# A change to a kernel

A Trainium2 kernel in raw Bass. Each change is traced through the code before it is run; then its result is given, and at the end why.

## The inputs

From the reference program:

~~~python
D_MODEL = 2048
BATCH = 1
SEQ = 256
DEPTH = 1
HEAD_DIM = 128
N_MIX_HEADS = D_MODEL // HEAD_DIM
A_HEADS = N_MIX_HEADS // 4
B_HEADS = (N_MIX_HEADS - A_HEADS) // 2
C_HEADS = N_MIX_HEADS - A_HEADS - B_HEADS
A_DK = HEAD_DIM
A_DV = HEAD_DIM
A_W = A_HEADS * A_DK
B_W = B_HEADS * HEAD_DIM
C_W = C_HEADS * HEAD_DIM
MIX_W = A_W + B_W + C_W
IN_SPLITS = [A_W, A_W, A_W, A_W, B_W, B_W, B_W, B_HEADS, C_W, C_W, C_W]
IN_COLS = sum(IN_SPLITS)
A_CHUNK = 64
B_Q_BLOCK = 128
C_BLOCK = 256
C_TOPK = 3
C_Q_BLOCK = 64
D_FF = 5632
CONV_W = 3
PLE_DIM = 256
EPS = 1e-6
TINY = 1e-30
NEG = -1e30
MIX_WIDTH = D_MODEL
BLOCK = 128
SWA_HEADS = 16
SWA_KV_HEADS = 2
SWA_HEAD_DIM = 64
SWA_GROUP = SWA_HEADS // SWA_KV_HEADS
WINDOW = 128
REL_BUCKETS = 32
REL_MAX_DIST = 128
MLA_HEADS = 8
MLA_Q_RANK = 384
MLA_KV_RANK = 128
MLA_NOPE_DIM = 128
MLA_ROPE_DIM = 64
MLA_V_DIM = 128
MLA_QK_DIM = MLA_NOPE_DIM + MLA_ROPE_DIM
ROPE_THETA = 10000.0
D_FF_2 = 4 * D_MODEL
OFF_SWA_Q = 0
def setup_inputs(seed=0):
    out = dict(first_inputs(seed))
    for name, value in second_inputs(seed + 1).items():
        if name != "x":
            out[name + "_2"] = value
    return out
def setup_inputs(seed=0):
    import zlib
    import numpy as np
    out = dict(_drawn_inputs(seed))
    spreads = {}
    factors = {'attn_norm': 3.946,
     'fox_bf': 4.395,
     'hgrn_onorm': 8.0,
     'fox_qnorm': 8.0,
     'fox_knorm': 8.0,
     'moba_qnorm': 8.0,
     'moba_knorm': 8.0,
     'ffn_norm': 4.233,
     'conv_b': 8.0,
     'ple_norm': 64.0,
     'b_mod_2': 5.096,
     'attn_norm_g_2': 8.0,
     'swa_sinks_2': 200.0,
     'rel_bias_2': 12.301,
     'mla_q_norm_g_2': 31.587,
     'mla_kv_norm_g_2': 38.469,
     'mlp_norm_g_2': 22.836,
     'final_norm_g_2': 21.845}
    for name, (base, spread) in spreads.items():
        noise = np.random.default_rng([zlib.crc32(name.encode()), seed]).standard_normal(out[name].shape)
        drawn = base * np.exp(spread * noise) if base else spread * noise
        out[name] = __import__('jax').numpy.asarray(drawn.astype(out[name].dtype))
    for name, factor in factors.items():
        out[name] = (out[name] * factor).astype(out[name].dtype)
    return out
~~~

## The kernel

This version passes the check below. Parts that the changes do not touch are left out, as marked.

~~~python
from contextlib import ExitStack
import numpy as np
import concourse.bass as bass
from concourse import mybir
F32 = mybir.dt.float32
F32R = mybir.dt.float32r
ACT = mybir.ActivationFunctionType
ALU = mybir.AluOpType
AX = mybir.AxisListType
P = 128
T = 256
DM = 2048
KB = DM // P
# ... lines 14 to 18 left out
D_FF = 5632
# ... lines 20 to 27 left out
CH = 8
NC1 = D_FF // (CH * P)
CH_LAST = D_FF // P - CH * NC1
# ... lines 31 to 37 left out
KEY_HALVES = (0, 0, 1, 0, 1, 0, 1, 0, 1, 0)
# ... lines 39 to 63 left out
        before = dict(self.n)
# ... lines 65 to 77 left out
HA = timed((H_EXP, "exp_nf"), (H_EXP, "lb_exp"), (H_LN, "ln"), (H_SIGQ, "sig_q"), (H_V + 1, "vtok"),
           *[(H_LV + H_STEP * n + 1, f"exp{m}") for n, m in enumerate(LVL + [128])], (H_GATE, "sig_g"),
           (H_END, "at01"), (H_END + 1, "sq"), (H_END + 2, "rms"))
# ... lines 81 to 85 left out
def build(nc, a):
    ctx = ExitStack()
    with ctx:
        base = [16512]
        def at(name, shape, off_kb, dt=F32):
            return nc.alloc_sbuf_tensor_at(name, shape, dt, offset=base[0] + int(off_kb * 1024))
        def sem(name):
            return ctx.enter_context(nc.semaphore(name))
# ... lines 94 to 101 left out
        mix = at("mix", [P, KB, T], 128)
# ... lines 103 to 115 left out
        ones = at("ones", [P, P], 181.5)
# ... lines 117 to 128 left out
        sq = at("sq", [P, 2, 4, T], T0)
# ... lines 130 to 136 left out
        sqs = at("sqs", [P, 4, T], T0 + 15)
# ... lines 138 to 163 left out
        hs = at("hs", [P, CH, 2, T], 148, F32R)
        hs2 = [at("hs2a", [P, CH, 2, T], 64, F32R), at("hs2b", [P, CH, 2, T], 128, F32R)]
# ... lines 166 to 168 left out
        px = at("px", [P, 2, 2, T], 148 + 2 * CH_LAST, F32R)
# ... lines 170 to 173 left out
        PS = [ctx.enter_context(nc.psum_tensor(f"ps{i}", [P, 512], F32)) for i in range(8)]
        rel_dram = nc.dram_tensor("rel_rows", [SWA_H, 384], F32, kind="Internal").ap()
        c_dram = nc.dram_tensor("c_silu", [KB, P], F32, kind="Internal").ap()
        s_raw = [sem(f"raw_loaded{i}") for i in range(RAW)]
        s_round, s_split, s_used, s_evac = map(sem, ("hi_rounded", "lo_ready", "half_used", "block_taken"))
        s_modl = [sem(f"mod_loaded{i}") for i in range(MOD_SLOTS)]
        s_modu, s_mod = sem("mod_used"), sem("mod_ready")
        s_dch = sem("dve_chain")
        s_par, s_p, s_c, s_hm, s_cs, s_cact = map(sem, (
            "params_loaded", "p_loaded", "c_loaded", "hmask_loaded", "cossin_loaded", "c_exp_ready"))
        s_crow, s_cw, s_cb = map(sem, ("c_silu_ready", "c_silu_written", "c_spread"))
        s_x = [sem(f"x_loaded{g}") for g in range(4)]
# ... lines 186 to 191 stand in the diff
        s_ch, s_cl = sem("latent_hi_ready"), sem("latent_pair_ready")
        s_sq, s_sqh, s_sqs, s_ssq, s_rms, s_yn, s_yh, s_xs = map(sem, (
            "squares_ready", "squares_halved", "squares_added", "square_sums", "rms_ready", "normed",
            "x_hi_ready", "x_pair_ready"))
        s_ha, s_hv, s_hp = map(sem, ("hgrn_act", "hgrn_dve", "hgrn_pe"))
        s_hsq, s_hss, s_hrms, s_hr, s_hb, s_hn, s_qk = map(sem, (
            "head_squares", "head_square_sums", "head_rms", "head_rstd", "head_rstd_spread",
            "head_normed", "qk_ready"))
        s_vT, s_vt, s_fa, s_fv = map(sem, ("v_transposed", "v_tokens", "gate_act", "gate_dve"))
        s_sc, s_lg, s_nm, s_ex, s_pr, s_tr, s_pt, s_pv, s_oe = map(sem, (
            "scores_ready", "scores_taken", "neg_max_ready", "exp_ready", "probs_ready",
            "probs_transposed", "probsT_copied", "pv_ready", "out_taken"))
        s_rl, s_rp, s_rr, s_rw, s_rb = map(sem, (
            "rel_loaded", "rel_rows_psum", "rel_rows_sbuf", "rel_rows_written", "bias_loaded"))
        s_pm, s_kvr = map(sem, ("rope_swapped", "rope_done"))
        s_conv, s_gel, s_hy, s_hh, s_h = map(sem, ("conv_ready", "gelu_ready", "h_ready", "h_hi_ready", "h_pair_ready"))
        s_ps, s_pled = map(sem, ("ple_sigmoid", "ple_added"))
        s_lsq, s_rcol, s_rrow, s_yx = map(sem, ("last_squares", "root_by_token", "root_spread", "x_weighted"))
        s_fin, s_out = map(sem, ("final_ready", "out_stored"))
# ... lines 211 to 217 left out
        for name, nu, nb in (("A", U_A, 16), ("B", U_B, 19), ("C", U_C, 18), ("out", U_OUT, 16), ("outb", U_OUT, 16),
# ... lines 219 to 221 left out
                             ("out2", U_OUT, 16), ("out2b", U_OUT, 16), ("ffn2", U_FFN2, NC2 * (CH + KB))):
# ... lines 223 to 229 left out
        N_ATTN, N_FFN, N_PLE, N_ATTN2, N_MLP2, N_FINAL = range(6)
        XS = {}
        n = 0
        for name, k in (("attn", 16), ("mix", 16), ("ffn", 16), ("p", 2), ("ple", 16), ("attn2", 16),
                        ("mix2", 16), ("mlp2", 16), ("mlp2n", 16)):
            XS[name] = n
            n += k
        RSTD = {n: rstd_a if n == N_ATTN else rstd_b if n == N_ATTN2 else rstd for n in range(6)}
        def gemm_blocks(kind, h):
            if kind == "full":
                return [(0, [(t, 8 * h + t) for t in range(8)], h == 0, h == 1)]
            if kind == "eight":
                return [(h, [(t, t) for t in range(8)], True, True)]
            if kind == "quad":
                return [(2 * h + b, [(4 * b + k, k) for k in range(4)], True, True) for b in range(2)]
            raise ValueError(kind)
        NBLK = {"full": 1, "eight": 2, "quad": 4}
        XPAIR = [xs[:, k, :, :] for k in range(KB)]
# ... lines 248 to 251 left out
        XLAT = [xlat[:, k, :, :] for k in range(4)]
        XMIX = {"out": [xm[:, k, :, :] for k in range(KB // 2)] + XPAIR[8:16], "out2": XPAIR[8:16] + XPAIR[0:8]}
        SCALED = {"B": U_A, "C": U_A + U_B, "out": U_A + U_B + U_C,
                  "pleg": U_A + U_B + U_C + 2 * (D_FF // P)}
# ... lines 256 to 262 stand in the diff
        FOX_V, FOX_J, MOBA_N = 8, 13, 2 * U_C - 8
        MOBA_V = {30: 0, 34: 1}
        MIX_AT = 29
        MOBA_J = 1
# ... lines 267 to 273 stand in the diff
        normed_in = lambda u: share(KB, u, 3, 14)
        LATE_MODS = 18
        POOL_MODS = NMOD - LATE_MODS
# ... lines 277 to 289 left out
        def fox_job(h):
            sel = ident[0:B_H, h:h + 1]
            return dict(scores=lambda t: [(sec[:, S0 + h, qt(t)], sec[:, S0 + B_H + h, 0:keys(t)]),
                                          (sel.to_broadcast([B_H, P]), fnp[:, 1, 0:keys(t)])],
                        bias=causal, scale=1.0, slope=None, sink=None, row=lambda t: fqt[:, B_H * t + h:B_H * t + h + 1],
                        v=[vt[:, q, h * P:(h + 1) * P] for q in range(2)], rows=slice(0, P), out=mix[:, A_H + h, :])
        def moba_job(h):
            return dict(scores=lambda t: [(sec[:, S1 + h, qt(t)], sec[:, S1 + C_H + h, 0:keys(t)])],
                        bias=dist, scale=None, slope=SLOPES[h], sink=None,
                        v=[vt[:, q, h * P:(h + 1) * P] for q in range(2)], rows=slice(0, P), out=mix[:, A_H + B_H + h, :])
# ... lines 300 to 302 left out
        FIRST_KEY = KEY_HALVES.index(1)
# ... lines 304 to 308 left out
        def swa_job(h):
            r = slice(SWA_D * (h % 2), SWA_D * (h % 2) + SWA_D)
            kv = h % SWA_KV
            return dict(scores=lambda t: [(sec2[r, SWA_Q[h // 2], qt(t)], sec2[r, SWA_K, 0:keys(t)])],
                        bias=tbias[:, h, ::-1], scale=SWA_D ** -0.5, slope=None, sink=col("sink", h),
                        v=[vt[:, 0, q * P + kv * SWA_D:q * P + (kv + 1) * SWA_D] for q in range(2)],
                        rows=r, out=mix[r, h // 2, :])
        def mla_job(h):
            r = slice(MLA_R * (h % 2), MLA_R * (h % 2) + MLA_R)
            return dict(scores=lambda t: [(lat[:, QN + h, qt(t)], lat[:, KN + h, 0:keys(t)]),
                                          (lat[r, QR + h // 2, qt(t)], sec2[r, KR, 0:keys(t)])],
                        bias=causal, scale=(MLA_N + MLA_R) ** -0.5, slope=None, sink=None,
                        v=[vt[:, q, h * P:(h + 1) * P] for q in range(2)], rows=slice(0, P), out=mix[:, 8 + h, :])
        @block.sync
        def _(sp):
# ... lines 324 to 336 left out
            for dst, src in ((ident[:, :], a["ident"]), (dist[:, :], a["dist"]), (causal[:, :], a["causal"])):
                sp.dma_start(dst, src).then_inc(s_const, 16)
# ... lines 339 to 355 left out
        def _(pool):
# ... lines 357 to 374 left out
            pool.wait_ge(s_xs, XS["p"] + 2)
# ... lines 376 to 380 left out
            pool.wait_ge(s_rw, 16)
            pool.wait_ge(s_used, 2 * FIRST["in2"][0])
            for g in range(4):
# ... lines 384 to 390 stand in the diff
        @block.tensor
        def _(pe):
            c = Counts(pe, h=0, b=0, hp=0)
            def unit(kind, src, xwait=None, between=None, joined=False):
                for half in range(2):
                    if between:
                        between(half)
                    hh, b = c.n["h"], c.n["b"]
                    pe.wait_ge(s_split, c.val("h", hh + 1))
                    hi, lo = wh[:, hh % HS, :], wl[:, hh % HS, :]
                    for bi, tiles, first, last in gemm_blocks(kind, half):
                        if first and b + bi >= 4:
                            pe.wait_ge(s_evac, c.val("b", b + bi - 3))
                        out = PS[(b + bi) % 4]
                        for n, (t, k) in enumerate(tiles):
                            if xwait is not None and (half == 0 or kind == "full"):
                                pe.wait_ge(s_xs, xwait + k + 1)
                            w = slice(t * P, (t + 1) * P)
                            s, e = first and n == 0, last and n == len(tiles) - 1
                            xh, xl, pair = src[k][:, 0, :], src[k][:, 1, :], src[k].rearrange("p a t -> p (a t)")
                            if joined:
                                N = xh.shape[-1]
                                nc.tensor.matmul(out[:, 0:N], hi[:, w], xh, start=s, stop=False)
                                nc.tensor.matmul(out[:, 0:N], hi[:, w], xl, start=False, stop=False)
                                m = nc.tensor.matmul(out[:, 0:N], lo[:, w], xh, start=False, stop=e)
                            elif e and not s:
                                nc.tensor.matmul(out[:, 0:T], lo[:, w], xh, start=False, stop=False)
                                m = nc.tensor.matmul(out[:, :], hi[:, w], pair, start=False, stop=True)
                            else:
                                nc.tensor.matmul(out[:, :], hi[:, w], pair, start=s, stop=e)
                                m = nc.tensor.matmul(out[:, 0:T], lo[:, w], xh, start=False,
                                                     stop=e, skip_group_check=e)
# ... lines 423 to 434 stand in the diff
                    for j in (2 * i - 2, 2 * i - 1):
                        pe.wait_ge(s_hsq, 6 * m + j + 1)
                        for q in range(2):
# ... lines 438 to 494 left out
            def hgrn(i):
# ... lines 496 to 514 left out
                if i == H_END + 2:
                    pe.wait_ge(s_ha, HA["sq"])
# ... lines 517 to 525 left out
            def first_blocks():
                for h in range(2 * FIRST_BLOCKS):
                    q, t = divmod(h, FIRST_BLOCKS)
                    for g in ENTRY_SUMS.get(h, ()):
                        square_sums(N_ATTN, g)
# ... lines 531 to 534 left out
                    for g in range(2):
                        low = []
                        for k in range(4 * g, 4 * g + 4):
                            pair = XPAIR[8 * q + k]
                            if t == 0:
                                pe.wait_ge(s_xs, XS["attn"] + 8 * q + k + 1)
                            last = q == 1 and k == 7
                            high = lambda: nc.tensor.matmul(PS[t][:, :], hi[:, k * P:(k + 1) * P],
                                                            pair.rearrange("p a t -> p (a t)"),
                                                            start=q == 0 and k == 0, stop=last)
                            if last:
                                nc.tensor.matmul(PS[t][:, 0:T], lo[:, k * P:(k + 1) * P], pair[:, 0, :], start=False, stop=False)
# ... lines 547 to 551 left out
                            else:
                                m = nc.tensor.matmul(PS[t][:, 0:T], lo[:, k * P:(k + 1) * P], pair[:, 0, :], start=False, stop=False)
# ... lines 554 to 559 left out
                c.n["b"] += FIRST_BLOCKS
            pe.wait_ge(s_ones, 2)
            first_blocks()
            for u in range(FIRST_BLOCKS, U_A):
                unit("full", XPAIR, between=lambda q: hgrn(2 * u + q))
            for u in range(U_A, U_A + U_B):
                unit("full", XPAIR, between=lambda q: hgrn(2 * u + q))
# ... lines 567 to 594 left out
            for u in range(U_C):
                unit("full", XPAIR, between=lambda q: fox(2 * u + q))
            def moba(i):
                if i == 1:
                    pe.wait_ge(s_scl, SCALED["out"])
                    pe.wait_ge(s_vt, 4)
                    moba_v(2)
                for j in moba_steps(i):
# ... lines 603 to 615 stand in the diff
                for _ in range(KB // 2):
                    unit("eight", hpairs(buf))
            def ups(src, n=CH, name=None, late_sums=None, joined=False):
# ... lines 619 to 626 stand in the diff
                ups(XFFN)
                down(hs)
                ups(XFFN)
            ups(XFFN, CH_LAST)
            down(hs)
            ups(XFFN, CH_LAST)
            pe.wait_ge(s_xs, XS["p"] + 2)
# ... lines 634 to 645 left out
                            m = nc.tensor.matmul(out, lo, XP[k][:, 0, :], start=False, stop=k == 1)
                m.then_inc(s_used, 1)
                c.n["h"] += 1
                c.n["b"] += 2
# ... lines 650 to 668 stand in the diff
                    for t in range(2):
                        m = nc.tensor.transpose(PS[7][:, qt(t)], sec2[:, SWA_V, qt(t)], ident[:, :])
                    m.then_inc(s_vT, 1)
                if i == LAT + 1:
                    pe.wait_ge(s_hsq, 13)
                    pe.wait_ge(s_oe, J_SWA + SWA_EARLY - JOB_LAG)
                    for k in range(3):
                        m = nc.tensor.matmul(PS[7][:, 0:T], ones[:, :], hsq4[:, k, :], start=k == 0, stop=k == 2)
                    m.then_inc(s_hss, 1)
                    nc.tensor.matmul(PS[7][:, T:2 * T], ones[:, :], hsq4[:, 3, :], start=True, stop=True).then_inc(s_hss, 1)
# ... lines 679 to 687 left out
            for u in range(U_IN2):
                unit("full", XD, XS["attn2"] if u == 0 else None, lambda q: swa(2 * u + q), True)
            pe.wait_ge(s_cl, 3)
            for n in range(2 * (U_UQ + U_UKV)):
# ... lines 692 to 705 left out
                src = XLAT[3:4] if KEY_HALVES[n] else XLAT[0:3]
                for q in range(nb):
                    pe.wait_ge(s_evac, b + q - 3)
                    for r in range(2):
                        out = PS[(b + q) % 4][:, r * T:(r + 1) * T]
                        for k, pair in enumerate(src):
                            t = (2 * q + r) * len(src) + k
                            hi, lo = wh[:, hh % HS, t * P:(t + 1) * P], wl[:, hh % HS, t * P:(t + 1) * P]
                            nc.tensor.matmul(out, hi, pair[:, 0, :], start=k == 0, stop=False)
                            nc.tensor.matmul(out, hi, pair[:, 1, :], start=False, stop=False)
                            m = nc.tensor.matmul(out, lo, pair[:, 0, :], start=False, stop=k == len(src) - 1)
# ... lines 717 to 719 left out
            def mla(i):
                if i == 0:
                    pe.wait_ge(s_evac, FIRST["out2"][1])
                    pe.wait_ge(s_oe, J_MLA)
                if i < MLA_H // 2:
                    v_transposes(7, lat[:, VN:VN + MLA_H, :], i)
                for j in mla_steps(i):
# ... lines 727 to 733 stand in the diff
            pe.wait_ge(s_xs, XS["mlp2n"] + KB)
            for _ in range(NC2 // 2 - 1):
                for q in range(2):
                    down(hs2[q])
                    ups(XPAIR)
            down(hs2[0])
            c.n["hp"] += CH
            pe.wait_ge(s_h, c.n["hp"])
            def token_sums(src, first, last):
# ... lines 743 to 761 stand in the diff
            m.then_inc(s_rrow, 1)
        @block.scalar
        def _(act):
            c = Counts(act, h=0, b=0, t=0, g=0, y=0, k=0)
            def rnd(h):
                if h < 2 * UNITS:
# ... lines 768 to 770 left out
                    elif h == 2:
                        act.wait_ge(s_w2, 16)
                    elif h in (1, 3):
                        act.wait_ge(s_raw[u], 16)
                    elif h % 2 == 0:
# ... lines 776 to 781 left out
            def step(after=None, between=None, first=None, late=None):
                for q in range(2):
# ... lines 784 to 791 left out
                    if between:
                        between(q)
# ... lines 794 to 807 left out
            def latent_take(n):
                b, q = FIRST["uq"][1] + sum(LATENT_BANKS[:n]), LATENT_BANKS[n] - 1
                act.wait_ge(s_used, c.n["h"])
# ... lines 811 to 818 stand in the diff
                if r == 0 and 0 <= g < 3:
                    ready(g)
                    squares(n, g)
# ... lines 822 to 828 stand in the diff
                    nc.scalar.activation(XOF[name][k][:, 0, 0:T], x[:, k, :], ACT.Copy, scale=GAIN[name][:, k:k + 1]
                                         ).then_inc(s_yh, 1)
            def shift_hi(n, shift):
# ... lines 832 to 846 left out
            def head_norm(m, s0, i):
                if 0 <= i < 3:
                    for j in (2 * i, 2 * i + 1):
                        if j >= 2:
                            act.wait_ge(s_hss, 6 * m + j - 1)
                        nc.scalar.activation(hsq[:, j % 2, :], sec[:, s0 + 2 * j:s0 + 2 * j + 2, :]
                                             .rearrange("p a t -> p (a t)"), ACT.Square).then_inc(s_hsq, 1)
# ... lines 854 to 885 left out
            nc.scalar.activation(small[:, 36:37], ones[:, 0:1], ACT.Copy)
# ... lines 887 to 906 left out
            def hgrn(i):
# ... lines 908 to 936 left out
                if i == H_END + 1:
                    act.wait_ge(s_hp, HP["o"])
                    for g in range(2):
                        m = nc.scalar.activation(kq[:, 2 * g:2 * g + 2, :].rearrange("p a t -> p (a t)"),
                                                 PS[6 + g][:, :], ACT.Square)
# ... lines 942 to 946 left out
            for i in range(2 * FIRST_BLOCKS):
                if i > FIRST_BLOCKS:
# ... lines 949 to 952 left out
            for u in range(FIRST_BLOCKS, U_A):
                step(between=lambda q: hgrn(2 * u + q), first=low_half_a)
            for u in range(U_A, U_A + U_B):
                step(between=lambda q: hgrn(2 * u + q), first=low_half_a)
# ... lines 957 to 986 left out
            def moba(i):
# ... lines 988 to 997 left out
            def eights(phase, jobs_done, between, n, into_next, mixed, begin=None):
                for u in range(U_OUT):
                    step(between=lambda q: between(2 * u + q))
                act.wait_ge(s_oe, jobs_done)
                b = FIRST[phase][1] + KB
                def second(i):
                    if i:
                        act.wait_ge(s_evac, b + i)
                        hi_x(into_next, [i - 1])
                    early_squares(n, i, SQ_EIGHT, 4, lambda g: act.wait_ge(s_evac, b + 4 * g + 4))
                act.wait_ge(s_xs, XS[mixed] + 16)
                if begin:
                    begin()
                for u in range(U_OUT):
                    step(between=lambda q: second(2 * u + q))
                act.wait_ge(s_evac, b + KB)
                hi_x(into_next, [KB - 1])
                root_table()
                squares(n, 3)
# ... lines 1017 to 1059 left out
            for _ in range(NC1 - 1):
                c.n["k"] += 1
                gates(first=low_half, after=lambda: h_hi(hs, CH - 1))
                downs(lambda: tap(CH - 1), lambda: gelu(CH - 1))
                ups(hs)
            c.n["k"] += 1
            gates(CH_LAST, low_half, lambda: h_hi(hs, CH - 1))
            downs(lambda: tap(CH_LAST - 1), lambda: gelu(CH_LAST - 1))
            ups(hs, CH_LAST, last=hi_p)
            def proj_take(n):
                act.wait_ge(s_used, c.n["h"])
                act.wait_ge(s_evac, FIRST["plep"][1] + 2 * n)
                for q in range(2):
                    nc.scalar.activation(mix[:, 4 * n + 2 * q:4 * n + 2 * q + 2, :].rearrange("p a t -> p (a t)"),
                                         PS[(FIRST["plep"][1] + 2 * n + q) % 4][:, :], ACT.Copy).then_inc(s_evac, 1)
            low_half()
            for n in range(2 * U_PLEP):
# ... lines 1077 to 1079 left out
                if n == 0:
                    h_hi(hs, CH_LAST - 1)
# ... lines 1082 to 1084 left out
            def last_down(i):
# ... lines 1086 to 1088 left out
                early_squares(N_PLE, i, SQ_QUAD, 2, lambda g: act.wait_ge(s_evac, b + 4 * g + 4))
            for u in range(KB // 4):
                step(between=lambda q: last_down(2 * u + q))
            act.wait_ge(s_evac, b + KB)
            hi_x("ple", (KB - 2, KB - 1))
            squares(N_PLE, 3)
# ... lines 1095 to 1109 left out
            for j in range(U_PLEG):
                step((lambda: sigmoid(j - 1)) if j > 2 else (lambda: root(N_PLE)) if j == 2 else None,
                     lambda q: ((shifted(j) if q else None), rel_rows(2 * j + q),
                                early_squares(N_ATTN2, 2 * j + q, SQ_PLE, 8, lambda g: act.wait_ge(s_pled, 4 * g + 4))),
# ... lines 1114 to 1120 left out
            def swa(i):
# ... lines 1122 to 1134 left out
                for j in swa_steps(i):
                    job_step(J_SWA, swa_job, SWA_H, j)
                    k, r = divmod(j - JOB_LAG, 2)
                    if r and k >= 0:
                        act.wait_ge(s_oe, J_SWA + 2 * k + 2)
                        his("in2", XMIX["out2"][k:], [mix[:, k, :]])
                if i == LAT - 1:
                    act.wait_ge(s_evac, FIRST["in2"][1] + CKV + 1)
                    nc.scalar.activation(hsq4[:, :, :], sec2[:, CQ:CQ + 4, :], ACT.Square).then_inc(s_hsq, 1)
            for u in range(U_IN2):
                step((lambda: squares(N_ATTN2, 3), root_table, lambda: root(N_ATTN2))[u] if u < 3 else lambda: in2_bias(u - 1),
# ... lines 1146 to 1155 left out
            def mla(i):
# ... lines 1157 to 1160 left out
                for h in out_taken(mla_steps, i):
                    act.wait_ge(s_oe, J_MLA + h + 1)
                    his("out2", XMIX["out2"][8 + h:], [mix[:, 8 + h, :]])
            eights("out2", J_END, mla, N_MLP2, "mlp2", "mix2", lambda: shift_hi(1, SH2))
# ... lines 1165 to 1170 left out
            def relu2(n):
# ... lines 1172 to 1177 left out
                nc.scalar.activation(yf[:, y % 2, :], u, ACT.Square).then_inc(s_hy, 1)
                h_hi(hs2[n // CH], n % CH)
            for n in range(2 * CH):
                step((lambda: root(N_MLP2)) if n == 2 else (lambda: relu2(n - 1)) if n > 2 else None,
                     late=(lambda: (relu2(0), relu2(1))) if n == 2 else lambda: hi_normed(normed_in(n)))
            def ffn2_body(first):
                downs2(first)
                ups2(hs2[0])
                downs2(lambda: h_hi(hs2[0], CH - 1))
                ups2(hs2[1])
            ffn2_body(lambda: relu2(2 * CH - 1))
            for _ in range(NC2 // 2 - 2):
                ffn2_body(lambda: h_hi(hs2[1], CH - 1))
            downs2(lambda: h_hi(hs2[1], CH - 1))
            def weighted(k):
# ... lines 1193 to 1200 stand in the diff
                    weighted(i - 1)
                early_squares(N_FINAL, i, SQ_EIGHT, 4, lambda g: act.wait_ge(s_evac, FIRST["end"][1] - KB + 4 * g + 4))
            act.wait_ge(s_used, 2 * (UNITS - KB // 2))
            for u in range(KB // 2):
# ... lines 1205 to 1211 stand in the diff
        @block.vector
        def _(dve):
            c = Counts(dve, h=0, b=0, c=0, m=0, g=0, y=0, l=0, t=0, k=0)
# ... lines 1215 to 1240 left out
            def take(dst):
                nc.vector.tensor_reduce(dst, bank()[:, :].rearrange("p (a t) -> p t a", a=2), AX.X, ALU.add
                                        ).then_inc(s_evac, 1)
            def take_scaled(dst, tmps, by):
# ... lines 1245 to 1247 left out
                nc.vector.tensor_tensor(tmp, bank()[:, 0:T], tmp, ALU.add).then_inc(s_evac, 1)
# ... lines 1249 to 1254 left out
            def add_joined(ks):
                for k in ks:
                    nc.vector.tensor_tensor(x[:, k, :], bank()[:, 0:T], x[:, k, :], ALU.add).then_inc(s_evac, 1)
                dve.wait_ge(s_evac, c.n["b"])
            def add_blocks(ks, gate=None):
                bs = [bank() for _ in ks]
                for q in range(2):
                    ins = []
                    for k, b in zip(ks, bs):
                        if gate is None:
                            ins.append(nc.vector.tensor_tensor(x[:, k, :], b[:, q * T:(q + 1) * T], x[:, k, :], ALU.add))
                        else:
                            ins.append(nc.vector.scalar_tensor_tensor(x[:, k, :], b[:, q * T:(q + 1) * T],
                                                                      gate[:, k:k + 1], x[:, k, :], ALU.mult, ALU.add))
# ... lines 1269 to 1273 left out
            def mods(n):
                for j in range(n):
                    m = c.n["m"]
                    dve.wait_ge(s_modl[m % 2], 16 * (m // 2 + 1))
                    nc.vector.tensor_tensor_reduce(out=modraw[:, m % 2, :], in0=modraw[:, m % 2, :],
                                                   in1=cb[:, (m % 2) * 1024:(m % 2 + 1) * 1024],
                                                   scale=1.0, scalar=0.0, op0=ALU.mult, op1=ALU.add,
                                                   accum_out=modp[:, m:m + 1]).then_inc(s_modu, 1)
                    c.n["m"] += 1
            def fulls(n, ev, nmod=lambda j: 0, between=lambda i: None, late=0, jobs=lambda i: None):
                for j in range(n):
                    half((lambda: ev(j - 1)) if j > late else None, after=lambda: between(2 * j), pre=lambda: jobs(2 * j))
                    half((lambda: [ev(k) for k in range(late)]) if late and j == late else None,
                         after=lambda: (between(2 * j + 1), mods(nmod(j))), pre=lambda: jobs(2 * j + 1))
                tail(lambda: ev(n - 1))
            def eights(phase, jobs_done, between, jobs, n, into_next, gate=None, begin=None):
                def second(i):
                    if i == 1 and begin:
                        begin()
                    if i:
                        lo_x(into_next, [i - 1])
                    early_adds(n, i, SQ_EIGHT + 1, 4)
                for part in range(2):
                    if part:
                        dve.wait_ge(s_oe, jobs_done)
                    for i in range(2 * U_OUT):
                        half((lambda: add_blocks([i - 1], gate)) if i else None,
                             after=lambda: (second(i) if part else between(i)), pre=None if part else lambda: jobs(i))
                    tail(lambda: add_blocks([KB - 1], gate))
                lo_x(into_next, [KB - 1])
                square_adds(n, 3)
            def lo_x(name, ks):
                for k in ks:
                    dve.wait_ge(s_yh, XS[name] + k + 1)
# ... lines 1308 to 1318 left out
            def lo(ready, pair, src, shift=None):
                dve.wait_ge(s_yh, ready + 1)
                hi = pair[:, 0, :].bitcast(F32)
                if shift is None:
                    m = nc.vector.tensor_tensor(pair[:, 1, :], src, hi, ALU.subtract)
                else:
# ... lines 1325 to 1337 stand in the diff
                    square_adds(n, g)
            def normed(ks):
                for k in ks:
                    if k >= 4:
                        dve.wait_ge(s_xs, XS["mlp2n"] + k - 3)
                    nc.vector.scalar_tensor_tensor(yn[:, k % 4, :], x[:, k, :], GAIN["mlp2"][:, k:k + 1], rstd[:, 0:T],
                                                   ALU.mult, ALU.mult).then_inc(s_yn, 1)
            def normed_lo(ks):
                for k in ks:
                    lo(XS["mlp2n"] + k, XPAIR[k], yn[:, k % 4, :], SH2[:, k:k + 1])
# ... lines 1348 to 1361 left out
            def job_step(j0, make, n, j):
                if j < n:
# ... lines 1364 to 1367 left out
                    for t in range(2):
                        s, b = PS[4 + J % 2][:, part(t)], d["bias"][:, T - keys(t):T]
                        if "row" in d:
                            m = nc.vector.scalar_tensor_tensor(prob[:, J % 3, part(t)], s, d["row"](t), b, ALU.add, ALU.add)
                        elif d["slope"] is None:
                            m = nc.vector.scalar_tensor_tensor(prob[:, J % 3, part(t)], s, d["scale"], b, ALU.mult, ALU.add)
                        else:
                            m = nc.vector.scalar_tensor_tensor(prob[:, J % 3, part(t)], b, d["slope"], s, ALU.mult, ALU.add)
# ... lines 1376 to 1384 left out
                if 0 < j <= n:
                    d, J = make(j - 1), j0 + j - 1
                    dve.wait_ge(s_ex, J + 1)
                    if d["sink"] is not None:
                        link(nc.vector.tensor_tensor(stat(J, 1), stat(J, 1), stat(J, 2), ALU.add))
# ... lines 1390 to 1394 left out
            nc.vector.memset(ones[:, :], 1.0).then_inc(s_ones, 1)
# ... lines 1396 to 1408 left out
            def entry(i):
# ... lines 1410 to 1413 left out
                if i == 5:
                    dve.wait_ge(s_cact, 1)
                    link(nc.vector.tensor_scalar(cexp[:, :], cexp[:, :], 1.0, None, ALU.add))
# ... lines 1417 to 1424 left out
            def decays(k):
# ... lines 1426 to 1435 left out
                mask = hmask[:, 0 if prev == 0 else 1 + LVL.index(prev), :].unsqueeze(1).to_broadcast([P, A_H, P])
# ... lines 1437 to 1448 left out
            mixf = mix[:, 0:4, :].rearrange("p h t -> p (h t)")
            def hgrn(i):
                k, r = divmod(i - H_LV, H_STEP)
                if i == H_EXP:
# ... lines 1453 to 1457 left out
                    link(nc.vector.tensor_scalar(oml, lbc, -1.0, 1.0, ALU.mult, ALU.add))
                    link(nc.vector.tensor_scalar(kk[:, :, :], kq[:, :, :], 1.0 / TINY, None, ALU.min))
                    link(nc.vector.tensor_scalar(kq[:, :, :], kk[:, :, :], 1.0, None, ALU.add))
                if i in H_REC:
                    n = 2 * H_REC.index(i)
                    link(nc.vector.reciprocal(kq[:, n:n + 2, :], kq[:, n:n + 2, :]))
                if i == H_KEY:
                    link(*[nc.vector.scalar_tensor_tensor(kk[:, h, :], kk[:, h, :], oml[:, h:h + 1], kq[:, h, :],
                                                          ALU.mult, ALU.mult) for h in range(A_H)])
                    link(*[nc.vector.tensor_scalar(kq[:, h, :], kq[:, h, :], oml[:, h:h + 1], lbc[:, h:h + 1],
                                                   ALU.mult, ALU.add) for h in range(A_H)])
# ... lines 1469 to 1471 left out
                if i == H_SCAN:
                    dve.wait_ge(s_ha, HA["ln"])
                    nc.vector.tensor_tensor(f4, f4, kq[:, :, :], ALU.add).then_inc(s_hv, 1)
# ... lines 1475 to 1534 left out
            def fox(i):
                head_norm(0, S0, gsc[:, 0:1], cols("fk"), i)
                if i == FOX_V:
                    nc.vector.tensor_scalar(z, z, cols("bf")[0:B_H, :], None, ALU.add).then_inc(s_fv, 1)
                if i == FOX_V + 2:
                    dve.wait_ge(s_fa, 2)
                    link(nc.vector.tensor_scalar(z, z, 0.0, None, ALU.min))
                    nc.vector.tensor_scalar(gtmp[:, :], gtmp[:, :], 1.0, None, ALU.add).then_inc(s_fv, 1)
# ... lines 1543 to 1562 left out
            def moba(i):
# ... lines 1564 to 1575 left out
            def conv(j):
# ... lines 1577 to 1580 left out
                nc.vector.scalar_tensor_tensor(cv[:, q, :], hg[:, q, 0:T], w(0), cv[:, q, :], ALU.mult, ALU.add).then_inc(s_conv, 1)
# ... lines 1582 to 1623 left out
            def lo_p():
                for k in range(2):
                    dve.wait_ge(s_yh, XS["p"] + k + 1)
# ... lines 1627 to 1659 left out
            def ple_add(j):
                dve.wait_ge(s_ps, j + 1)
                link(nc.vector.tensor_tensor(up[:, j % 2, :], yf[:, j % 2, :], mix[:, j, :], ALU.mult))
                nc.vector.tensor_tensor(x[:, j, :], x[:, j, :], up[:, j % 2, :], ALU.add).then_inc(s_pled, 1)
# ... lines 1664 to 1743 left out
            def rope(r):
                if 0 <= r < len(ROPE):
# ... lines 1746 to 1753 left out
                    nc.vector.tensor_tensor(b, rtmp[:, 0, :], rtmp[:, 1, :], ALU.add).then_inc(s_kvr, 1)
# ... lines 1755 to 1764 left out
            def mla(i):
# ... lines 1766 to 1768 left out
            dve.wait_ge(s_evac, FIRST["out2"][1])
# ... lines 1770 to 1813 left out
            dve.wait_ge(s_rms, N_FINAL + 1)
# ... lines 1815 to 1832 left out
    at = [0]
# ... lines 1834 to 1948 left out
~~~

## The check

Each version is built for the chip and then run in the instruction-level simulator with its race detector on. The run must end, and the outputs must be finite and agree with the reference within bounds. A version can fail by a data race, a semaphore race, a deadlock, NaN or inf, wrong values, a read of memory that it has not written, or a refusal by the build. The simulator fills memory that was never written with NaN and refuses most reads of bytes that still belong to an earlier tile. The race detector takes semaphore waits and drains, with what follows from them, as order. Queue order serves between TensorE's matmuls and transposes, except in the row-tile case below; on another engine it does not order a compute instruction's write after an earlier compute instruction's read, whatever the distance. It also counts as data races, when nothing orders them, two engines on one PSUM bank and 32-partition quadrant, reads included; two matmuls from different row tiles of one tiling mode into one bank and quadrant; and two Pool instructions in which different Q7 cores both read or both write the same 16 partitions, the cores being counted from each operand's start partition. A wait on an engine's compute instruction covers its earlier compute instructions. Most reads of SBUF or PSUM bytes last written under another tensor's name are refused, padding included.

## Change 1, to the kernel above

~~~diff
--- before.py
+++ after.py
@@ -186,6 +186,7 @@
         s_w0, s_const = sem("first_half_loaded"), sem("constants_loaded")
         s_hc, s_scl, s_tap = sem("low_half_copied"), sem("block_scaled"), sem("last_tap_ready")
         s_ones = sem("ones_ready")
+        s_sqr = sem("squares_merged")
         s_w2 = sem("third_half_loaded")
         s_pick, s_fT, s_fq = sem("selectors_ready"), sem("gate_sums_transposed"), sem("gate_sums_by_query")
         s_sh = sem("shift_split")
@@ -256,7 +257,7 @@
         SCALED["in2"] = SCALED["pleg"] + U_PLEG
         SCALED["ffn2"] = SCALED["in2"] + U_IN2
         hpairs = lambda buf, n=CH: [buf[:, j, :, :] for j in range(n)]
-        FIRST_BLOCKS, ENTRY_SUMS = 4, {5: (0, 1), 6: (2,), 7: (3,)}
+        FIRST_BLOCKS, ENTRY_SUMS = 4, {6: (0,), 7: (1,)}
         MOD_UNIT = 5
         JOB_LAG = 3
         LEVELS = LVL + [128]
@@ -267,7 +268,8 @@
         REL_AT, VT_AT, LAT, SWA_EARLY, SWA_J = 24, 8, 19, 6, 8
         MLA_J = 2
         SQ_EIGHT, SQ_QUAD, SQ_PLE = 5, 3, 10
-        SUM_EIGHT, SUM_QUAD, SUM_PLE = (9, 13), (7,), (14, 22, 30)
+        SUM_PLE = 30
+        summed_to = lambda n, i: sqs[:, 2 * (n % 2) + i, :]
         def share(n, i, first, end):
             i, m = i - first, end - first
             return range(n * i // m, n * (i + 1) // m) if 0 <= i < m else ()
@@ -384,7 +386,7 @@
                 src = bass.AP(tensor=rel_dram.tensor, offset=g * 4 * 384, ap=[[1, P], [384, 4], [1, T]])
                 pool.dma_start(tbias[:, 4 * g:4 * g + 4, :], src).then_inc(s_rb, 16)
             mod_loads(POOL_MODS + MOD_SLOTS, POOL_MODS + 8)
-            pool.wait_ge(s_ssq, 4 * N_ATTN2 + 4)
+            pool.wait_ge(s_ssq, 2 * N_ATTN2 + 2)
             pool.dma_start(cossin[:, :, :], a["cossin"]).then_inc(s_cs, 16)
             pool.dma_start(perm[:, :], a["perm"]).then_inc(s_cs, 16)
             mod_loads(POOL_MODS + 8, NMOD)
@@ -423,12 +425,9 @@
                     m.then_inc(s_used, 1)
                     c.n["h"] += 1
                 c.n["b"] += NBLK[kind]
-            def square_sums(n, g):
-                pe.wait_ge(s_sqs, 4 * n + g + 1)
-                nc.tensor.matmul(PS[4][:, 0:T], ones[:, :], sqs[:, g, :], start=g == 0, stop=g == 3).then_inc(s_ssq, 1)
-            def early_sums(n, i, at):
-                if i in at:
-                    square_sums(n, at.index(i))
+            def square_sums(n, i):
+                pe.wait_ge(s_sqs, 2 * n + i + 1)
+                nc.tensor.matmul(PS[4][:, 0:T], ones[:, :], summed_to(n, i), start=i == 0, stop=i == 1).then_inc(s_ssq, 1)
             def head_norm(m, i):
                 if 1 <= i < 4:
                     pe.wait_ge(s_pick, 3)
@@ -603,13 +602,12 @@
                     if j == 0:
                         pe.wait_ge(s_hn, 12)
                     job_step(J_MOBA, moba_job, C_H, j)
-            def eights(name, src, between, n):
+            def eights(name, src, between):
                 for u in range(U_OUT):
                     unit("eight", src[0:8], XS[name] if u == 0 else None, lambda q: between(2 * u + q))
                 for u in range(U_OUT):
-                    unit("eight", src[8:16], XS[name] + 8 if u == 0 else None,
-                         lambda q: early_sums(n, 2 * u + q, SUM_EIGHT))
-            eights("mix", XMIX["out"], moba, N_FFN)
+                    unit("eight", src[8:16], XS[name] + 8 if u == 0 else None)
+            eights("mix", XMIX["out"], moba)
             def down(buf):
                 c.n["hp"] += CH
                 pe.wait_ge(s_h, c.val("hp", c.n["hp"]))
@@ -619,8 +617,8 @@
                 for j in range(n):
                     unit("full", src, XS[name] if name and j == 0 else None, joined=joined)
                     if j == 1 and late_sums is not None:
-                        square_sums(late_sums, 2)
-                        square_sums(late_sums, 3)
+                        square_sums(late_sums, 0)
+                        square_sums(late_sums, 1)
             ups(XFFN, name="ffn", late_sums=N_FFN)
             ups(XFFN)
             for _ in range(NC1 - 1):
@@ -650,19 +648,20 @@
             pe.wait_ge(s_h, CH * NC1 + CH_LAST)
             c.n["hp"] += CH_LAST
             for u in range(KB // 4):
-                unit("quad", hpairs(hs, CH_LAST), between=lambda q: early_sums(N_PLE, 2 * u + q, SUM_QUAD), joined=True)
+                unit("quad", hpairs(hs, CH_LAST), joined=True)
             def pleg(i):
-                early_sums(N_ATTN2, i, SUM_PLE)
+                if i == SUM_PLE:
+                    square_sums(N_ATTN2, 0)
                 if i == REL_AT:
                     pe.wait_ge(s_rl, 32)
                     nc.tensor.matmul(PS[5][0:SWA_H, 0:384], relb[:, :], oneh[:, :], start=True, stop=True).then_inc(s_rp, 1)
             for u in range(U_PLEG):
                 unit("full", XPAIR, XS["ple"] if u == 0 else None, lambda q: pleg(2 * u + q))
-                for g in ((1, 2), (3,))[u] if u < 2 else ():
-                    square_sums(N_PLE, g)
+                if u < 2:
+                    square_sums(N_PLE, u)
             def swa(i):
                 if i == 4:
-                    square_sums(N_ATTN2, 3)
+                    square_sums(N_ATTN2, 1)
                 if i == VT_AT:
                     pe.wait_ge(s_rr, 1)
                     pe.wait_ge(s_evac, FIRST["in2"][1] + SWA_V + 1)
@@ -727,7 +726,7 @@
                     if j == 0:
                         pe.wait_ge(s_kvr, len(ROPE))
                     job_step(J_MLA, mla_job, MLA_H, j)
-            eights("mix2", XMIX["out2"], mla, N_MLP2)
+            eights("mix2", XMIX["out2"], mla)
             pe.wait_ge(s_sh, 4)
             ups(XD, name="mlp2", late_sums=N_MLP2, joined=True)
             ups(XD, joined=True)
@@ -743,19 +742,14 @@
                 for t in range(2):
                     m = nc.tensor.matmul(PS[4 + t][:, 0:1], src[:, qt(t)], ones[:, 0:1], start=first, stop=last)
                 m.then_inc(s_ssq, 1)
-            def final_sums(i):
-                if i in SUM_EIGHT:
-                    g = SUM_EIGHT.index(i)
-                    pe.wait_ge(s_sqs, 4 * N_FINAL + g + 1)
-                    token_sums(sqs[:, g, :], g == 0, False)
             for u in range(KB // 2):
-                unit("eight", hpairs(hs2[1]), between=lambda q: final_sums(2 * u + q))
+                unit("eight", hpairs(hs2[1]))
             assert c.n["h"] == 2 * UNITS and c.n["b"] == FIRST["end"][1]
-            pe.wait_ge(s_sqs, 4 * N_FINAL + 3)
-            token_sums(sqs[:, 2, :], False, False)
+            pe.wait_ge(s_sqs, 2 * N_FINAL + 1)
+            token_sums(summed_to(N_FINAL, 0), True, False)
             for k in range(4):
                 pe.wait_ge(s_lsq, k + 1)
-                token_sums(sq[:, 1, k, :], False, k == 3)
+                token_sums(sq[:, 1, (k + 2) % 4, :], False, k == 3)
             pe.wait_ge(s_rcol, 1)
             for t in range(2):
                 m = nc.tensor.matmul(PS[6][:, qt(t)], rcol[:, t:t + 1].to_broadcast([P, P]), ident[:, :], start=True, stop=True)
@@ -811,8 +805,10 @@
                 act.wait_ge(s_evac, b + q)
                 nc.scalar.activation(LATENT_DST[n][q], PS[(b + q) % 4][:, :], ACT.Copy).then_inc(s_evac, 1)
             def squares(n, g):
-                if 4 * n + g >= 2:
-                    act.wait_ge(s_sqs, 4 * n + g - 1)
+                if g >= 2:
+                    act.wait_ge(s_sqr, 2 * n + g - 1)
+                elif n:
+                    act.wait_ge(s_sqs, 2 * n - 1 + g)
                 nc.scalar.activation(sq[:, g % 2, :, :], x[:, 4 * g:4 * g + 4, :], ACT.Square).then_inc(s_sq, 1)
             def early_squares(n, i, first, every, ready):
                 g, r = divmod(i - first, every)
@@ -822,7 +818,7 @@
             def root_table():
                 nc.scalar.activation(small[:, 36:37], col("eps"), ACT.Sqrt)
             def root(n):
-                act.wait_ge(s_ssq, 4 * n + 4)
+                act.wait_ge(s_ssq, 2 * n + 2)
                 nc.scalar.activation(RSTD[n][:, 0:T], PS[4][:, 0:T], ACT.Sqrt, scale=1.0 / DM, bias=col("eps")).then_inc(s_rms, 1)
             def hi_x(name, ks):
                 for k in ks:
@@ -1193,8 +1189,10 @@
                 act.wait_ge(s_evac, FIRST["end"][1] - KB + k + 1)
                 if k >= KB - 4:
                     if k == KB - 4:
-                        act.wait_ge(s_sqs, 4 * N_FINAL + 2)
-                    nc.scalar.activation(sq[:, 1, k - KB + 4, :], x[:, k, :], ACT.Square).then_inc(s_lsq, 1)
+                        act.wait_ge(s_sqr, 2 * N_FINAL + 1)
+                    if k == KB - 2:
+                        act.wait_ge(s_sqr, 2 * N_FINAL + 2)
+                    nc.scalar.activation(sq[:, 1, (k - KB + 6) % 4, :], x[:, k, :], ACT.Square).then_inc(s_lsq, 1)
                 nc.scalar.activation(y[:, k, :], x[:, k, :], ACT.Copy, scale=cols("final")[:, k:k + 1]).then_inc(s_yx, 1)
             def final(i):
                 if i:
@@ -1205,7 +1203,7 @@
                 step(between=lambda q: final(2 * u + q))
             root_table()
             weighted(KB - 1)
-            act.wait_ge(s_ssq, 4 * N_FINAL + 7)
+            act.wait_ge(s_ssq, 2 * N_FINAL + 5)
             for t in range(2):
                 m = nc.scalar.activation(rcol[:, t:t + 1], PS[4 + t][:, 0:1], ACT.Sqrt, scale=1.0 / DM, bias=col("eps"))
             m.then_inc(s_rms, 1)
@@ -1325,13 +1323,17 @@
                     m = nc.vector.scalar_tensor_tensor(pair[:, 1, :], src, shift, hi, ALU.add, ALU.subtract)
                 m.then_inc(s_xs, 1)
             def square_adds(n, g):
-                q = g % 2
+                pair, other = sq[:, g % 2, 0:2, :], sq[:, 1 - g % 2, 0:2, :]
                 dve.wait_ge(s_sq, 4 * n + g + 1)
-                nc.vector.tensor_tensor(sq[:, q, 0:2, :], sq[:, q, 0:2, :], sq[:, q, 2:4, :], ALU.add).then_inc(s_sqh, 1)
+                nc.vector.tensor_tensor(pair, pair, sq[:, g % 2, 2:4, :], ALU.add).then_inc(s_sqh, 1)
                 dve.wait_ge(s_sqh, 4 * n + g + 1)
-                if n:
-                    dve.wait_ge(s_ssq, 4 * n + g - 3)
-                nc.vector.tensor_tensor(sqs[:, g, :], sq[:, q, 0, :], sq[:, q, 1, :], ALU.add).then_inc(s_sqs, 1)
+                if g in (1, 2):
+                    nc.vector.tensor_tensor(pair, pair, other, ALU.add).then_inc(s_sqr, 1)
+                    dve.wait_ge(s_sqr, 2 * n + g)
+                if g >= 2:
+                    if n >= 2:
+                        dve.wait_ge(s_ssq, 2 * n + g - 5)
+                    nc.vector.tensor_tensor(summed_to(n, g - 2), pair[:, 0, :], pair[:, 1, :], ALU.add).then_inc(s_sqs, 1)
             def early_adds(n, i, first, every):
                 g, r = divmod(i - first, every)
                 if r == 0 and 0 <= g < 3:
~~~

### Trace

1. The diff, in order.
- New semaphore `s_sqr`.
- `ENTRY_SUMS` becomes `{6: (0,), 7: (1,)}`.
- `SUM_*` tuples shrink to `SUM_PLE = 30`; `summed_to(n, i)` names `sqs` slot 2*(n%2)+i.
- Pool's `s_ssq` wait becomes 2n+2.
- PE `square_sums` does two matmuls per norm into `PS[4]`; `early_sums` goes.
- `ups`, `pleg` and `swa` get new indices; `eights` and the quad loop lose their early sums.
- `final_sums` goes; the tail sums one `sqs` slot and four rotated `sq[:, 1, ...]` slots.
- ACT `squares`, `root`, `weighted` and the last root wait change.
- DVE `square_adds` merges groups 0, 1 and 2.

2. Numbers: N_ATTN=0, N_FFN=1, N_PLE=2, N_ATTN2=3, N_MLP2=4, N_FINAL=5. Is the sum still complete? g=0 halves `sq[0]` into its pair. g=1 halves `sq[1]`, then `tensor_tensor(pair, pair, other, ALU.add)` adds pair 0. g=2 halves a new `sq[0]` and adds pair 1, so it holds groups 0, 1 and 2, and writes `summed_to(n, 0)`. g=3 merges nothing and writes `summed_to(n, 1)`. Each group is counted once; only rounding order differs.

3. Can ACT overwrite `sq` before DVE has read it? g=2 rewrites `sq[0]`, which the g=1 merge reads; it waits `s_sqr` 2n+1, that merge's increment. g=3 rewrites `sq[1]`, read by the g=2 merge; it waits 2n+2. In the next norm g=0 waits `s_sqs` 2n-1, the previous norm's g=2 sum out of `sq[0]`; g=1 waits 2n, its g=3 sum. For n=0 no earlier norm exists. Every reuse waits on its last reader.

4. DVE against itself: the Trainium skill's VectorE page says the DRAIN does not make a same-engine read after write safe. The halving is waited by `dve.wait_ge(s_sqh, 4 * n + g + 1)`, the merge by `dve.wait_ge(s_sqr, 2 * n + g)`. The counts fit: g=1 gives 2n+1, g=2 gives 2n+2. At g=2, `other` is pair 1, already waited for. The g=3 halving writes pair 1 after the waited g=2 merge read it. The next norm's g=0 halving writes pair 0 after ACT's `s_sqs` wait and the new `s_sq`. These orders rest on waits rather than on the queue.

5. The `sqs` slots against PE: even norms use slots 0 and 1, odd ones 2 and 3. A slot's last reader is norm n-2, sum i, whose increment takes `s_ssq` to 2(n-2)+i+1 = 2n-3+i. DVE waits 2n+g-5 with i=g-2: the same number. n=2 waits 1 and 2; n=4 waits 5 and 6; n=5 at g=2 waits 7. For n=0 and n=1 the slots are fresh between norms. PE waits `s_sqs` 2n+i+1, matching the producer. Whether another tensor shares the `sqs` bytes is in left-out lines. Each norm's slots are written at the g=2 and g=3 places (the final norm's at g=2 only), where the old kernel also wrote `sqs`.

6. `PS[4]`: `start=i == 0, stop=i == 1` opens and closes one group. Could the first write meet ACT's read of `PS[4]` in `root(n-1)`? The chain is `s_sqs` 2n+1, from `s_sq`, from ACT `squares(n, 2)`, later than `root(n-1)`: for example `root(N_PLE)` at j=2 and N_ATTN2's squares from i=10 on. Job scores also use `PS[4 + J % 2]`. The mix and mla sums come after those jobs' outputs were awaited by `jobs_done`, and the DVE completion behind `s_sqs` covers DVE's earlier score reads. N_ATTN2's group is open from `pleg` 30 to `swa` 4; `pleg` 24 writes `PS[5]`, and `SWA_J = 8` puts the swa jobs later. The collision question closes there.

7. Can the later ACT waits form a cycle? In `eights`, ACT issues g=0, 1, 2 at i=5, 9, 13; DVE adds at 6, 10, 14. ACT at 13 now needs DVE's 10, which needs `hi_x` through 9, issued at ACT's 10. ACT's g=3 needs DVE's g=2 at 14, while ACT has already waited `s_evac` b+KB, issued past that point. In the quad phase ACT squares at 3, 5, 7 and g=3 follows `hi_x("ple", (KB - 2, KB - 1))`; DVE's call for g=2 there is left out, but the `s_sq` for g=2 that it needs is issued earlier. In the ple phase the squares come at 10, 18, 26 and g=3 in `in2`; each wait points to an earlier group.

8. PE waits: entry sum 0 at h=6 needs group 2 and sum 1 at h=7 needs group 3, the groups the old table asked for at those trips. FFN and MLP2 sum both after `j == 1`, where groups 2 and 3 already stood. N_PLE sums after `pleg` units 0 and 1; `root(N_PLE)` is in ACT's j=2 step. PE can finish those two units first, since a full unit takes one of four banks. N_ATTN2's last sum is at `swa(4)`, unit 2, matching `root(N_ATTN2)` at u=2. No PE wait moved ahead of its producer.

9. The final norm: `final(i)` runs `weighted(i-1)` before the squares of trip i. `weighted(12)` at i=13 waits `s_sqr` 11, the g=1 merge, whose squares were issued at i=9. It writes `sq[1, 2]`; k=13 writes slot 3. Those halves were last read by the g=1 halving, before that merge. k=14 at i=15 writes slot 0 after `s_sqr` 12, the g=2 merge that reads pair 1; its squares were issued at i=13, so ACT does not block itself. k=15 writes slot 1, covered too. Slots (k-10)%4 are 2, 3, 0, 1; PE reads (k+2)%4 for k=0..3, also 2, 3, 0, 1, each after `s_lsq` k+1.

10. PE's tail: `s_sqs` 11 is N_FINAL's g=2 sum, then `token_sums(summed_to(N_FINAL, 0), True, False)` starts columns in `PS[4]` and `PS[5]`, and k=3 stops them. `s_ssq` has 10 from five norms and gets 5 more: 15 = 2*5+5, ACT's wait. Pool waits 8 = 2*3+2, N_ATTN2 complete.

11. Legality: the new merge is an fp32 `tensor_tensor` on [P, 2, T] SBUF views of one tensor, with all operands starting at partition 0. `s_sqr` is incremented by DVE alone, and each target meets one increment order. The old names' other printed uses were all converted; the total number of semaphores is not countable from the printed lines.

12. Weighing: no certain or possible fault was found. The riskiest access is ACT's write of `sq[:, 1, 0, :]` at k=14 while the g=2 merge may read pair 1; `act.wait_ge(s_sqr, 2 * N_FINAL + 2)` closes it. What stays open is aliasing of `sqs` in left-out lines. The forecast is a pass.

Verdict before the run: it passes the check (chance of passing: 88 in 100).

### Result

The version passed the check. It also gave the right result on a Trainium2 chip.

## Why change 1 passed

A near version deadlocked:

~~~text
DeadlockException: Deadlock detected!
simulate(): machine quiescent with 44 timeline(s) still parked — deadlock:
  core 0 I-15390: parked on SemWait { wait: SyncWait { sync_type: semaphore, id: 142, ant_name: Some("squares_added"), wait_mode: sem_ge_imm, wait_value: Some(11), wait_reg: None }, receive_overhead_ns: 29 }
  core 0 I-19212: parked on SemWait { wait: SyncWait { sync_type: semaphore, id: 132, ant_name: Some("squares_merged"), wait_mode: sem_ge_imm, wait_value: Some(12), wait_reg: None }, receive_overhead_ns: 8 }
[cut]
~~~

From that version to this one:

~~~diff
--- before.py
+++ after.py
@@ -750,5 +750,5 @@
             for k in range(4):
                 pe.wait_ge(s_lsq, k + 1)
-                token_sums(sq[:, 1, k, :], False, k == 3)
+                token_sums(sq[:, 1, (k + 2) % 4, :], False, k == 3)
             pe.wait_ge(s_rcol, 1)
             for t in range(2):
@@ -1190,6 +1190,8 @@
                 if k >= KB - 4:
                     if k == KB - 4:
+                        act.wait_ge(s_sqr, 2 * N_FINAL + 1)
+                    if k == KB - 2:
                         act.wait_ge(s_sqr, 2 * N_FINAL + 2)
-                    nc.scalar.activation(sq[:, 1, k - KB + 4, :], x[:, k, :], ACT.Square).then_inc(s_lsq, 1)
+                    nc.scalar.activation(sq[:, 1, (k - KB + 6) % 4, :], x[:, k, :], ACT.Square).then_inc(s_lsq, 1)
                 nc.scalar.activation(y[:, k, :], x[:, k, :], ACT.Copy, scale=cols("final")[:, k:k + 1]).then_inc(s_yx, 1)
             def final(i):
~~~

The tightest place is the end of the final norm, where ACT reuses `sq[:, 1, ...]` for the last four blocks while DVE may still be reading it for the g=2 merge. By the code, `final(i)` runs `weighted(i - 1)` before `early_squares`. With `SQ_EIGHT = 5` and a spacing of 4, the squares come at i = 5, 9 and 13. So `weighted(12)` runs at i = 13, before the g=2 squares are issued.

The near version made k = 12 wait `s_sqr` 2*5+2 = 12. That is the g=2 merge, which first needs `s_sq` 23 from the squares queued behind that wait: ACT blocked itself. The message matches: a wait on "squares_merged" for 12 (likely ACT's) and one on "squares_added" for 11 (likely PE's `pe.wait_ge(s_sqs, 2 * N_FINAL + 1)`) are parked.

Now k = 12 waits only for 11, the g=1 merge, whose squares were issued at i = 9. It and k = 13 write slots 2 and 3, last read by the g=1 halving. Slots 0 and 1, read by the g=2 merge, are left to k = 14 and 15, behind `act.wait_ge(s_sqr, 2 * N_FINAL + 2)`. At k = 14, i = 15, the squares of i = 13 are already issued. PE reads `(k + 2) % 4`, the same order.

The trace in hindsight. The forecast was right. Step 9 decided it: it placed `weighted(12)` at i = 13 and the wait for 12 at k = 14, after the g=2 squares, "so ACT does not block itself". Recounted, the slots 2, 3, 0, 1, the `s_sqr` values 11 and 12 and step 10's final `s_ssq` of 15 hold. 

Step 5 left the aliasing of the `sqs` bytes to left-out lines; the passing run shows no fault from it on this kernel. Step 7's DVE call in the quad phase, step 6's use of `SWA_J` and step 11's semaphore total also rested on unprinted code; the build and the run met no fault in them.

To carry over. When a buffer's reuse is tied to a later merge, find where the same engine issues that merge's inputs: a wait placed before them deadlocks. Check too that the slots written before that wait are ones the merge does not read.
